# A change to a kernel

A Trainium2 kernel in Tile. Each change is traced through the code before it is run; then its result is given, and at the end why.

## The inputs

From the reference program:

~~~python
D_MODEL = 1024
BATCH = 1
SEQ = 256
DEPTH = 2
GRID_W = 64
CTX_LEN = 256
HEAD_DIM = 64
BRANCH_WIDTH = 256
N_BRANCH = 4
A_HEADS = 4
A_KV_HEADS = 2
A_GROUP = A_HEADS // A_KV_HEADS
Q_BLOCK = 128
ROPE_THETA = 10000.0
B_HEADS = 4
B_KEY_DIM = 64
B_VAL_DIM = 64
B_CHUNK = 64
C_GROUPS = 4
C_GROUP_DIM = BRANCH_WIDTH // C_GROUPS
C_WINDOWS = (2, 4, 8, 16)
D_HEADS = 4
NA_WIN_R = 8
NA_WIN_C = 16
D_FF = 2816
N_MOD = 9
EPS = 1e-6
ATTN_SCALE = HEAD_DIM ** -0.5
IN_SPLITS = (
    A_HEADS * HEAD_DIM, A_KV_HEADS * HEAD_DIM, A_KV_HEADS * HEAD_DIM,
    B_HEADS * B_KEY_DIM, B_HEADS * B_KEY_DIM, B_HEADS * B_KEY_DIM, B_HEADS * B_VAL_DIM, B_HEADS * B_VAL_DIM,
    BRANCH_WIDTH,
    D_HEADS * HEAD_DIM, D_HEADS * HEAD_DIM, D_HEADS * HEAD_DIM,
    N_BRANCH * D_MODEL,
)
IN_WIDTH = sum(IN_SPLITS)
kernel_name = 'hybrid_prefix_dit_block'
_drawn_inputs = setup_inputs
def setup_inputs(seed: int = 0) -> dict:
    key = jax.random.key(seed)
    ks = jax.random.split(key, 26)
    L, D = DEPTH, D_MODEL
    def w(k, shape, fan_in, gain=1.0):
        return jax.random.normal(k, shape, jnp.float32) * (gain * fan_in ** -0.5)
    def g(k, shape):
        return 1.0 + 0.02 * jax.random.normal(k, shape, jnp.float32)
    def nrm(k, shape, s):
        return s * jax.random.normal(k, shape, jnp.float32)
    return {
        'x': nrm(ks[0], (BATCH, SEQ, D), 1.0),
        'c': nrm(ks[1], (BATCH, D), 1.0),
        'ctx': nrm(ks[2], (BATCH, CTX_LEN, D), 1.0),
        'c_ctx': nrm(ks[3], (D,), 1.0),
        'w_ada': w(ks[4], (L, D, N_MOD * D), D, 0.5),
        'b_ada': nrm(ks[5], (L, N_MOD * D), 0.01),
        'ffn1_norm': g(ks[6], (L, D)),
        'ffn1_w_gate': w(ks[7], (L, D, D_FF), D),
        'ffn1_w_up': w(ks[8], (L, D, D_FF), D),
        'ffn1_w_down': w(ks[9], (L, D_FF, D), D_FF),
        'mix_norm': g(ks[10], (L, D)),
        'w_in': w(ks[11], (L, D, IN_WIDTH), D),
        'a_q_norm': g(ks[12], (L, HEAD_DIM)),
        'a_k_norm': g(ks[13], (L, HEAD_DIM)),
        'b_lb_logits': nrm(ks[14], (L, 2, B_HEADS * B_KEY_DIM), 0.5),
        'b_o_norm': g(ks[15], (L, B_VAL_DIM)),
        'c_w_group': w(ks[16], (L, C_GROUPS, C_GROUP_DIM, C_GROUP_DIM), C_GROUP_DIM),
        'c_scale': g(ks[17], (L, BRANCH_WIDTH)),
        'd_rel_bias': nrm(ks[18], (L, D_HEADS, 2 * NA_WIN_R - 1, 2 * NA_WIN_C - 1), 0.1),
        'w_branch': w(ks[19], (L, N_BRANCH, BRANCH_WIDTH, D), BRANCH_WIDTH),
        'w_out': w(ks[20], (L, D, D), D),
        'ffn2_norm': g(ks[21], (L, D)),
        'ffn2_w_gate': w(ks[22], (L, D, D_FF), D),
        'ffn2_w_up': w(ks[23], (L, D, D_FF), D),
        'ffn2_w_down': w(ks[24], (L, D_FF, D), D_FF),
        'final_norm': g(ks[25], (D,)),
    }
def setup_inputs(seed=0):
    import zlib
    import numpy as np
    out = dict(_drawn_inputs(seed))
    spreads = {}
    factors = {'b_ada': 4.082,
     'ffn1_norm': 8.0,
     'mix_norm': 6.706,
     'a_q_norm': 8.0,
     'a_k_norm': 8.0,
     'b_o_norm': 8.0,
     'c_scale': 8.0,
     'd_rel_bias': 52.833,
     'ffn2_norm': 8.0,
     'final_norm': 7.899}
    for name, (base, spread) in spreads.items():
        noise = np.random.default_rng([zlib.crc32(name.encode()), seed]).standard_normal(out[name].shape)
        drawn = base * np.exp(spread * noise) if base else spread * noise
        out[name] = jnp.asarray(drawn.astype(out[name].dtype))
    for name, factor in factors.items():
        out[name] = (out[name] * factor).astype(out[name].dtype)
    return out
~~~

## The kernel

This version passes the check below. Parts that the changes do not touch are left out, as marked.

~~~python
from contextlib import ExitStack
from itertools import chain
import numpy as np
import concourse.bass as bass
import concourse.tile as tile
from concourse import mybir
from concourse._compat import with_exitstack
F32 = mybir.dt.float32
F32R = mybir.dt.float32r
U8 = mybir.dt.uint8
AF = mybir.ActivationFunctionType
ALU = mybir.AluOpType
AX = mybir.AxisListType
P = 128
L = 2
D = 1024
NK = D // P
T = 256
TT = 2 * T
HALF = ((0, T), (T, TT))
FF = 2816
NFC = FF // P
FH = NFC // 2
EPS = 1e-6
NEG = -1e30
COLD = ("00 10 a 20 a 01 11 a 21 a a 30 31 02 12 a 22 a 03 13 a 23 32 33 a a a 04 14 24 05 15 25 a 34 35 "
        "06 16 26 07 17 27 36 37").split()
RATE_FIRST, RATE_NEXT = 1.0, 0.62
O_AQ, O_AK, O_AV, O_BQ, O_BF, O_BB, O_BI, O_BG, O_C, O_DQ, O_DK, O_DV, O_G = (
    0, 256, 384, 512, 768, 1024, 1280, 1536, 1792, 2048, 2304, 2560, 2816)
U_BF, U_BQ, U_BI, U_AQ, U_AK, U_AV, U_DQ, U_DK, U_DV, U_BG, U_C = 0, 4, 6, 8, 10, 11, 12, 14, 16, 18, 20
N_UNITS = 22
C_BADA, C_N1, C_NM, C_N2, C_NF, C_QG, C_KG, C_OG, C_CS, C_LB, C_END = (
    0, 72, 80, 88, 96, 104, 105, 106, 107, 109, 117)
LINE = 32
PLACES = {(0, C_N1): (28, NK * TT + LINE, (28, 12)), (0, C_NM): (28, NK * TT + LINE, None),
          (0, C_N2): (28, NK * TT + LINE, (28, 12)), (1, C_N1): (28, NK * TT + LINE, (28, 12)),
          (1, C_NM): (16, NK * TT + TT, None), (1, C_N2): (16, NK * TT + TT, (48, 0))}
def ada_chunks(s):
    return (2 * s, 2 * s + 1, NK + 2 * s, NK + 2 * s + 1) if s < 4 else tuple(range(4 * s, 4 * s + 4))
class Net:
    def __init__(self, ctx, tc, ins, out):
        self.ctx, self.tc, self.nc, self.i, self.out = ctx, tc, tc.nc, ins, out
        self.n = 0
        pool = lambda name, **kw: ctx.enter_context(tc.tile_pool(name=name, **kw))
        self.cp = pool("const", bufs=1)
        self.wp = pool("weights", bufs=4)
        self.tp = pool("temps", bufs=2)
        self.ps = pool("psum", bufs=1, space=bass.MemoryType.PSUM)
        self.fill = self.apool = None
        self.steady, self.due = False, 0.0
    def mm(self, name="mm"):
        return self.ps.tile([P, TT], F32, tag="mm", bufs=3, name=name)
    def aux(self, name="aux"):
        return self.ps.tile([P, TT], F32, tag="aux", bufs=4, name=name)
    def split(self, src, hi, lo, on_act=True):
        nc = self.nc
        if on_act:
            nc.scalar.copy(hi, src)
        else:
            nc.vector.tensor_copy(hi, src)
        nc.vector.tensor_tensor(out=lo, in0=src, in1=hi.bitcast(F32), op=ALU.subtract)
    def unit(self, src, width=NK * P, pool=None, bufs=4):
        nc = self.nc
        pool = pool or self.wp
        raw = self.wp.tile([P, NK * P], F32, tag="raw", bufs=4, name="raw")
        hi = pool.tile([P, NK * P], F32R, tag="whi", bufs=bufs, name="whi")
        lo = pool.tile([P, NK * P], F32R, tag="wlo", bufs=bufs, name="wlo")
# ... lines 69 to 71 left out
        while self.due >= 1:
            self.due -= 1
            self.pump()
        return hi, lo
    def mm3(self, ps, w, xh, xl, ks, c0, c1, first=True, last=True, k0=0):
        nc = self.nc
        hi, lo = w
        n = len(ks)
        for j, k in enumerate(ks):
            wh = hi[:, (k0 + j) * P:(k0 + j + 1) * P]
            wl = lo[:, (k0 + j) * P:(k0 + j + 1) * P]
            a, b = xh[:, k, c0:c1], xl[:, k, c0:c1]
            nc.tensor.matmul(ps, wh, a, start=first and j == 0, stop=False)
            nc.tensor.matmul(ps, wh, b, start=False, stop=False)
            nc.tensor.matmul(ps, wl, a, start=False, stop=last and j == n - 1)
    def group(self, ws, pss, c0, c1, mid=iter(()), ks=range(NK), marks=(3, 5)):
        nc = self.nc
        for k in ks:
            if k in marks:
                next(mid, None)
            a, b = self.xh[:, k, c0:c1], self.xl[:, k, c0:c1]
            for (hi, lo), ps in zip(ws, pss):
                wh, wl = hi[:, k * P:(k + 1) * P], lo[:, k * P:(k + 1) * P]
                nc.tensor.matmul(ps, wh, a, start=k == 0, stop=False)
                nc.tensor.matmul(ps, wl, a, start=False, stop=False)
                nc.tensor.matmul(ps, wh, b, start=False, stop=k == NK - 1)
    def warm(self, func, after):
        self.nc.scalar.activation(self.junk, after, func)
    def pump(self):
        if self.fill and next(self.fill, None) is None:
            self.fill = None
    def consts(self):
        nc, cp, i = self.nc, self.cp, self.i
        self.x = cp.tile([P, NK, TT], F32, name="x")
        self.xs = cp.tile([P, 2 * NK * TT + TT + LINE], F32R, name="xs")
        self.cv = cp.tile([P, NK, 2], F32, name="cv")
        self.cols = [cp.tile([P, C_END], F32, name=f"cols{l}") for l in range(L)]
        self.mats = cp.tile([P, 3, P], F32, name="mats")
        self.ident, self.perm, self.bones = (self.mats[:, j] for j in range(3))
        for k in range(0, NK, 2):
            nc.sync.dma_start(self.x[:, k:k + 2], i["xT"][:, k:k + 2])
            if k == 0:
                nc.sync.dma_start(self.cv, i["cv"])
        nc.sync.dma_start(self.cols[0], i["cols"][0])
        self.eps = cp.tile([P, 1], F32, name="eps")
        nc.vector.memset(self.eps, EPS)
        self.junk = cp.tile([P, 1], F32, name="junk")
        self.warm(AF.Silu, self.eps)
        self.ones = cp.tile([P, P], F32, name="ones")
        nc.vector.memset(self.ones, 1.0)
        self.sil = cp.tile([P, NK, 32], F32, name="sil")
        nc.gpsimd.memset(self.sil, 0.0)
        nc.scalar.activation(self.sil[:, :, 0:2], self.cv, AF.Silu)
        self.pick = cp.tile([P, 32], F32, name="pick")
        nc.gpsimd.memset(self.pick, 0.0)
        for r in range(2):
            nc.gpsimd.memset(self.pick[64 * r:64 * r + 64, r:r + 1], 1.0)
        self.mod = [cp.tile([P, 72, 2], F32, name=f"mod{l}") for l in range(L)]
        self.have = [set() for _ in range(L)]
        ps = [self.aux("stat")[:, :T] for _ in range(2)]
        for k in range(NK):
            for r in range(2):
                sq = self.tp.tile([P, TT], F32, tag="nt", bufs=1, name="sq")[:, :T] if r else self.tp.tile(
                    [P, T], F32, tag="sq", name="sq")
                x = self.x[:, k, r * T:(r + 1) * T]
                if r:
                    nc.vector.tensor_tensor(out=sq, in0=x, in1=x, op=ALU.mult)
                else:
                    nc.scalar.activation(sq, x, AF.Square)
                nc.tensor.matmul(ps[r], self.ones, sq, start=k == 0, stop=k == NK - 1)
        self.rstd = {r: self.tp.tile([P, T], F32, tag="rstd", name="rstd") for r in range(2)}
        for r in range(2):
            nc.scalar.activation(self.rstd[r], ps[r], AF.Sqrt, scale=1.0 / D, bias=self.eps)
            nc.vector.reciprocal(self.rstd[r], self.rstd[r])
    def place(self, l, phase):
        h, d, o = PLACES[l, phase]
        self.xh, self.xl = (self.xs[:, a:a + NK * TT].rearrange("p (k t) -> p k t", t=TT) for a in (h, h + d))
        return o
    def keep_warm(self, n):
        ps = self.ps.tile([P, TT], F32, tag="ada", bufs=1, name="warm")
        for _ in range(n):
            self.nc.tensor.matmul(ps[:, :P], self.ones, self.ones, start=True, stop=True)
    def more_consts(self):
        nc, cp, i = self.nc, self.cp, self.i
        nc.sync.dma_start(self.cols[1], i["cols"][1])
        nc.sync.dma_start(self.mats, i["mats"])
        self.amask = cp.tile([P, 7, P], U8, name="amask")
        t = self.amask.rearrange("p a b -> p (a b)")
        r = self.wp.tile([P, NK * P], F32, tag="raw", bufs=4, name="craw")[:, :t.shape[1]]
        nc.sync.dma_start(r, i["amask"].rearrange("p a b -> p (a b)"))
        nc.gpsimd.tensor_copy(t, r)
    def bounds(self, pool):
        nc, cp = self.nc, self.cp
        lb = pool.tile([P, L, 4], F32, name="lb")
        e = pool.tile([P, 2, 4], F32, name="lbe")
        m = self.tp.tile([P, 4], F32, tag="rs", name="lbm")
        lg = self.cols[0][:, C_LB:C_LB + 8].rearrange("p (l h) -> p l h", l=2)
        nc.vector.tensor_tensor(out=m, in0=lg[:, 0], in1=lg[:, 1], op=ALU.max)
        for l in range(L):
            nc.vector.tensor_tensor(out=e[:, l], in0=lg[:, l], in1=m, op=ALU.subtract)
        nc.scalar.activation(e, e, AF.Exp)
        nc.vector.tensor_tensor(out=m, in0=e[:, 0], in1=e[:, 1], op=ALU.add)
        nc.vector.reciprocal(m, m)
        for l in range(L):
            nc.vector.tensor_tensor(out=e[:, l], in0=e[:, l], in1=m, op=ALU.mult)
        nc.vector.tensor_tensor(out=lb[:, 0], in0=e[:, 0], in1=e[:, 0], op=ALU.subtract)
        nc.vector.tensor_tensor(out=lb[:, 1], in0=e[:, 0], in1=e[:, 1], op=ALU.add)
        nc.vector.tensor_tensor(out=lb[:, 1], in0=lb[:, 1], in1=e[:, 0], op=ALU.subtract)
        self.fa = cp.tile([P, L, 4], F32, name="fa")
        self.fb = cp.tile([P, L, 4], F32, name="fb")
        nc.vector.tensor_scalar(out=self.fa, in0=lb, scalar1=-0.5, scalar2=0.5, op0=ALU.mult, op1=ALU.add)
        nc.vector.tensor_tensor(out=self.fb, in0=lb, in1=self.fa, op=ALU.add)
    def ada_load(self, l, s, k2, raw=None):
        if raw is None:
            raw = self.wp.tile([P, NK * P], F32, tag="raw", bufs=4, name="araw")
        self.nc.sync.dma_start(raw, self.i["wada"][l, s, k2])
        return raw.rearrange("p (k n) -> p k n", n=512)
    def ada_done(self, l, s, ps):
        nc = self.nc
        t = self.tp.tile([P, T], F32, tag="sq", name="adat")[:, :P]
        nc.vector.transpose(t, ps[:, :P])
        t = t.rearrange("p (b r) -> p b r", r=32)
        for j, m in enumerate(ada_chunks(s)[::2]):
            nc.vector.tensor_tensor(
                out=self.mod[l][:, m:m + 2], in0=t[:, 2 * j:2 * j + 2, 0:2],
                in1=self.cols[l][:, C_BADA + m:C_BADA + m + 2].unsqueeze(2).broadcast_to([P, 2, 2]), op=ALU.add)
            self.have[l] |= {m, m + 1}
    def ada_pe(self, l, s, ws, ps):
        nc = self.nc
        for k in range(NK):
            for g in range(4):
                nc.tensor.matmul(ps[32 * g:32 * g + 32, :P], self.sil[:, k], ws[k // 2][:, k % 2, g * P:(g + 1) * P],
                                 start=k == 0, stop=k == NK - 1, tile_position=(0, 32 * g))
            if k % 2 and k < NK - 1:
                yield True
        self.ada_done(l, s, ps)
    def ada(self, l, first):
        nc = self.nc
        for s in range(first, 18):
            self.within = True
            acc = [self.apool.tile([P, 512], F32, tag=f"aacc{r}", name="aacc") for r in range(2)]
# ... lines 213 to 225 left out
            ps = self.ps.tile([P, TT], F32, tag="ada", bufs=1, name="ada")
            t = self.apool.tile([P, 512], F32, tag="afold", name="afold")
# ... lines 228 to 237 left out
    def mods(self, l, j):
        while not set(range(j * NK, (j + 1) * NK)) <= self.have[l]:
            assert self.fill
            self.pump()
        return self.mod[l][:, j * NK:(j + 1) * NK]
    def gain(self, l, j, col):
        g = self.tp.tile([P, NK, 2], F32, tag="gain", name="gain")
        c = self.cols[l][:, col:col + NK].unsqueeze(2).broadcast_to([P, NK, 2])
        self.nc.vector.scalar_tensor_tensor(out=g, in0=self.mods(l, j), scalar=1.0, in1=c, op0=ALU.add, op1=ALU.mult)
        return g
    def gate(self, l, j):
        g = self.tp.tile([P, NK, 2], F32, tag="gate", name="gate")
        self.nc.vector.tensor_scalar(out=g, in0=self.mods(l, j), scalar1=0.5, scalar2=None, op0=ALU.mult)
        return g
    def fresh(self, segs):
        self.acc = {r: self.tp.tile([P, T], F32, tag="acc", name="acc") for r in segs}
        self.rstd = {}
    def square(self, m, r):
        nc = self.nc
        c0, c1 = HALF[r]
        x = self.x[:, m, c0:c1]
        if m == 0:
            nc.scalar.activation(self.acc[r], x, AF.Square)
        else:
            sq = self.tp.tile([P, T], F32, tag="sq", name="sq")
            nc.scalar.activation(sq, x, AF.Square)
            nc.vector.tensor_tensor(out=self.acc[r], in0=self.acc[r], in1=sq, op=ALU.add)
    def rms(self, ps, segs=(0, 1)):
        nc = self.nc
        a, b = 2 * segs[0], 2 * segs[-1] + 2
        s = self.tp.tile([P, 4], F32, tag="rs", name="rs")
        nc.scalar.activation(s[:, a:b], ps[:, a:b], AF.Sqrt, scale=1.0 / D, bias=self.eps)
        nc.vector.reciprocal(s[:, a:b], s[:, a:b])
        return lambda: self.spread(s, segs)
    def spread(self, s, segs):
        nc = self.nc
        ps = self.aux("spread")
        for r in segs:
            for j in range(2 * r, 2 * r + 2):
                nc.tensor.matmul(ps[:, j * P:(j + 1) * P], s[:, j:j + 1].broadcast_to([P, P]), self.ident,
                                 start=True, stop=True)
            self.rstd[r] = self.tp.tile([P, T], F32, tag="rstd", name="rstd")
            nc.scalar.copy(self.rstd[r], ps[:, r * T:(r + 1) * T])
    def stat(self, *segs):
        ps = self.aux("stat")
        for r in segs:
            for j in range(2 * r, 2 * r + 2):
                self.nc.tensor.matmul(ps[:, j:j + 1], self.acc[r][:, j % 2 * P:(j % 2 + 1) * P], self.ones[:, 0:1],
                                      start=True, stop=True)
        return self.rms(ps, segs)
    def apply(self, g, sh, r, ks=range(NK)):
        nc = self.nc
        c0, c1 = HALF[r]
        for j, k in enumerate(ks):
            if j % 2 == 0:
                pair = self.tp.tile([P, TT], F32, tag="nt", bufs=1, name="nt")
            t = pair[:, j % 2 * T:j % 2 * T + T]
            nc.vector.scalar_tensor_tensor(out=t, in0=self.x[:, k, c0:c1], scalar=g[:, k, r:r + 1], in1=self.rstd[r],
                                           op0=ALU.mult, op1=ALU.mult)
            hi = self.xh[:, k, c0:c1]
            nc.scalar.activation(hi, t, AF.Identity, bias=sh[:, k, r:r + 1])
            nc.vector.scalar_tensor_tensor(out=self.xl[:, k, c0:c1], in0=t, scalar=sh[:, k, r:r + 1],
                                           in1=hi.bitcast(F32), op0=ALU.add, op1=ALU.subtract)
    def update(self, ps, m, g, r, p0=0, sums=False):
        c0, c1 = HALF[r]
        x = self.x[:, m, c0:c1]
        self.nc.vector.scalar_tensor_tensor(out=x, in0=ps[:, p0:p0 + T], scalar=g[:, m, r:r + 1], in1=x,
                                            op0=ALU.mult, op1=ALU.add)
        if sums:
            self.square(m, r)
    def early(self, l):
        nc = self.nc
        g = self.gain(l, 7, C_N2)
        sh = self.mods(l, 6)
        hi = self.xh[:, :, T - 2:T]
        nc.scalar.copy(hi, sh)
        nc.vector.tensor_tensor(out=self.xl[:, :, T - 2:T], in0=sh, in1=hi.bitcast(F32), op=ALU.subtract)
        return g
    def early_chunk(self, g, m):
        nc = self.nc
        x = self.x[:, m, :T]
        hi = self.xh[:, m, T:TT]
        nc.scalar.mul(hi, x, g[:, m, 0:1])
        nc.vector.scalar_tensor_tensor(out=self.xl[:, m, T:TT], in0=x, scalar=g[:, m, 0:1], in1=hi.bitcast(F32),
                                       op0=ALU.mult, op1=ALU.subtract)
    def last_chunks(self, mm, gate, segs, g=None):
        self.warm(AF.Sqrt, self.acc[0][:, 0:1])
        for r in segs:
            c0, c1 = HALF[r]
            for m in (NK - 2, NK - 1):
                ps = self.mm("last")
                mm(m, ps[:, :T], c0, c1, self.stat_steps(0) if r == 1 and m == NK - 2 else iter(()))
                self.update(ps, m, gate, r, 0, True)
                if g is not None:
                    self.early_chunk(g, m)
        if len(segs) == 1 and g is None:
            self.stat(0)()
    def stat_steps(self, r):
        spread = self.stat(r)
        yield
        spread()
        yield
# ... lines 340 to 353 left out
    def early_units(self, ws, l, hp, hh, hl):
        nc = self.nc
        pss = [self.mm(), self.mm(), self.mm(), self.aux()]
        self.group(ws, [p[:, :T + 2] for p in pss], T - 2, TT, self.stat_steps(0), marks=(1, 3))
        g = self.gain(l, 7, C_N2)
        self.apply(g, self.mods(l, 6), 0)
        for c in range(2):
            s, u = (hp.tile([P, TT], F32, tag="sg", bufs=2, name="sg") for _ in range(2))
            b = self.tp.tile([P, 2], F32, tag="eb", name="eb")
            for j, t in enumerate((s, u)):
                ps = pss[2 * c + j]
                nc.vector.tensor_copy(b[:, j:j + 1], ps[:, 0:1])
                nc.vector.tensor_tensor(out=t[:, :T], in0=ps[:, 2:T + 2], in1=self.rstd[0], op=ALU.mult)
            nc.scalar.activation(s[:, :T], s[:, :T], AF.Silu, bias=b[:, 0:1])
            nc.vector.scalar_tensor_tensor(out=s[:, :T], in0=u[:, :T], scalar=b[:, 1:2], in1=s[:, :T],
                                           op0=ALU.add, op1=ALU.mult)
            self.split(s[:, :T], hh[:, c, :T], hl[:, c, :T])
    def hidden(self, hp, off):
        return tuple(hp.tile([P, FH * TT + pad], F32R, tag=t, name=t)[:, a:a + FH * TT].rearrange(
            "p (f t) -> p f t", t=TT) for t, pad, a in zip(("hh", "hl"), (48, 16), off))
    def cold_units(self, wgu, hp, evac, off):
        nc = self.nc
        gain = self.tp.tile([P, NK, 2], F32, tag="gain", name="gain")
        free = []
        def loads(j):
            ws = []
            for k2 in range(NK // 2):
                n = NK // 2 * j + k2
                if n % 5 == 0:
                    t = hp.tile([P, FH, TT], F32, tag=("hh", "hl")[n // 5 % 2], name="aspace")
                    t = t.rearrange("p a b -> p (a b)")
                    free.extend(t[:, q * NK * P:(q + 1) * NK * P] for q in range(5))
                ws.append(self.ada_load(0, j, k2, free.pop(0)))
            return ws
        pss = [self.mm(), self.mm(), self.mm(), self.aux()]
        aw = [loads(0)]
        def ada(j):
            ps = self.aux("ada") if j % 2 else self.ps.tile([P, TT], F32, tag="ada", bufs=1, name="ada")
            yield from self.ada_pe(0, j, aw[j], ps)
            mod = self.mod[0]
            c = self.cols[0][:, C_N1 + 2 * j:C_N1 + 2 * j + 2].unsqueeze(2).broadcast_to([P, 2, 2])
            nc.vector.scalar_tensor_tensor(out=gain[:, 2 * j:2 * j + 2], in0=mod[:, NK + 2 * j:NK + 2 * j + 2],
                                           scalar=1.0, in1=c, op0=ALU.add, op1=ALU.mult)
            for k in (2 * j, 2 * j + 1):
                for r in range(2):
                    self.apply(gain, mod, r, (k,))
            yield True
        for _ in ada(0):
            pass
        self.keep_warm(8)
        ws = [self.unit(wgu[u // 2, u % 2]) for u in range(4)]
        aw += [loads(j) for j in range(1, 4)]
        steps = chain.from_iterable(ada(j) for j in range(1, 4))
        for item in COLD:
            if item == "a":
                next(steps, None)
            else:
                u, k = int(item[0]), int(item[1])
                self.group(ws[u:u + 1], pss[u:], 0, TT, ks=(k,))
        hh, hl = self.hidden(hp, off)
        for j in range(2):
            evac(pss[2 * j], pss[2 * j + 1], hh, hl, j, 0, TT)
        self.more_consts()
        return hh, hl
    def ffn(self, l, wgu, wd, col, mods, segs, rate=0, whole=False, cold=False):
        nc, tc = self.nc, self.tc
        n = T * len(segs)
        gate = None
        off = self.place(l, col)
        with tc.tile_pool(name=f"ffn{col}_{l}", bufs=1) as hp:
            hp.tile([P, LINE // 2], F32, name="pad")
            self.apool, self.rate = hp, rate
            def evac(pg, pu, hh, hl, c, c0, c1):
                w = c1 - c0
                s = hp.tile([P, TT], F32, tag="sg", bufs=2, name="sg")
                nc.scalar.activation(s[:, :w], pg[:, :w], AF.Silu)
                nc.vector.tensor_tensor(out=s[:, :w], in0=s[:, :w], in1=pu[:, :w], op=ALU.mult)
                self.split(s[:, :w], hh[:, c, c0:c1], hl[:, c, c0:c1])
            for f in range(2):
                c = 0
                if cold and f == 0:
                    hh, hl = self.cold_units(wgu[l], hp, evac, off)
                    c = 2
                    self.steady = True
                else:
                    hh, hl = self.hidden(hp, off)
                while c < FH:
                    if f == 0 and c == 0:
                        def first(r, j0, pss):
                            for j in range(0, len(pss), 2):
                                evac(pss[j], pss[j + 1], hh, hl, c + (j0 + j) // 2, *HALF[r])
                        ws = [self.unit(wgu[l, c + j // 2, j % 2]) for j in range(4)]
                        if len(segs) == 1:
                            self.early_units(ws, l, hp, hh, hl)
                        else:
                            self.first_units(ws, l, col, mods[0], mods[1], segs, lambda r: (
# ... lines 450 to 454 left out
                    pg, pu = self.mm("pg"), self.mm("pu")
                    pool = hp if f == 0 and c == 2 else None
                    for j, p in ((0, pg), (1, pu)):
                        self.mm3(p[:, :n], self.unit(wgu[l, f * FH + c, j], NK * P, pool), self.xh, self.xl, range(NK), 0, n)
                    evac(pg, pu, hh, hl, c, 0, n)
                    c += 1
                if gate is None:
                    gate = self.gate(l, mods[2])
                if f == 1:
                    self.fresh(segs)
                def down(m, ps, c0, c1, mid=iter(()), ws=[None] * NK):
                    if ws[m] is None:
                        pool = hp if f == 1 and m >= NK - 2 else None
                        ws[m] = (self.unit(wd[l, f, m, :, :6 * P], 6 * P, pool),
                                 self.unit(wd[l, f, m, :, 6 * P:], (FH - 6) * P, pool))
                    self.mm3(ps, ws[m][0], hh, hl, range(6), c0, c1, last=False)
                    next(mid, None)
                    self.mm3(ps, ws[m][1], hh, hl, range(6, 9), c0, c1, first=False, last=False)
                    next(mid, None)
                    self.mm3(ps, ws[m][1], hh, hl, range(9, FH), c0, c1, first=False, k0=3)
                for m in range(NK - 2 * f):
                    ps = self.mm("pd")
# ... lines 477 to 484 left out
    def proj(self, l, u, n):
        ps = self.mm("proj")
        self.mm3(ps[:, :n], self.unit(self.i["win"][l, u]), self.xh, self.xl, range(NK), 0, n)
        return ps
    def proj_tok(self, l, u, out):
        nc = self.nc
        ws = [self.unit(self.i["win"][l, u + j]) for j in range(2)]
        for t2 in range(2):
# ... lines 493 to 503 left out
            yield True
    def head_rstd(self, sq, src, n, scale):
        nc = self.nc
        nc.scalar.activation(sq[:, :n], src[:, :n], AF.Square)
        ps = self.aux("hstat")
        nc.tensor.matmul(ps[:, :n], self.bones, sq[:, :n], start=True, stop=True)
        nc.scalar.activation(sq[:, :n], ps[:, :n], AF.Sqrt, scale=scale, bias=self.eps)
        nc.vector.reciprocal(sq[:, :n], sq[:, :n])
    def head_rms(self, sq, src, n):
        nc = self.nc
        nt = n // P
        nc.scalar.activation(sq[:, :n], src[:, :n], AF.Square)
        ps = self.aux("hstat")
        for j in range(nt):
            nc.tensor.matmul(ps[:, 2 * j:2 * j + 2], sq[:, j * P:(j + 1) * P], self.bones[:, 0:P:64],
                             start=True, stop=True)
        s = self.tp.tile([P, 8], F32, tag="hs", name="hs")
        nc.scalar.activation(s[:, :2 * nt], ps[:, :2 * nt], AF.Sqrt, scale=1.0 / 64, bias=self.eps)
        nc.vector.reciprocal(s[:, :2 * nt], s[:, :2 * nt])
        ps = self.aux("hspread")
        for j in range(nt):
            for h in range(2):
                nc.tensor.matmul(ps[64 * h:64 * h + 64, j * P:(j + 1) * P],
                                 s[:, 2 * j + h:2 * j + h + 1].broadcast_to([P, 64]), self.ident,
                                 start=True, stop=True)
        return ps
    def qk(self, tmp, src, n, gcol, out, rope):
        nc = self.nc
        rstd = tmp("rstd")
        nc.scalar.copy(out[:, :n], src[:, :n])
        ps = self.head_rms(rstd, out, n)
        nc.vector.scalar_tensor_tensor(out=out[:, :n], in0=out[:, :n], scalar=gcol, in1=ps[:, :n],
                                       op0=ALU.mult, op1=ALU.mult)
        ps = self.aux("swap")
        nc.tensor.matmul(ps[:, :T], self.perm, out[:, :T], start=True, stop=True)
        t = rstd[:, :T]
        nc.vector.tensor_tensor(out=t, in0=ps[:, :T], in1=rope[:, 1], op=ALU.mult)
        nc.vector.tensor_tensor(out=out[:, :T], in0=out[:, :T], in1=rope[:, 0], op=ALU.mult)
        nc.vector.tensor_tensor(out=out[:, :T], in0=out[:, :T], in1=t, op=ALU.add)
    def score_parts(self, pool, q, k, n, ks=None):
        nc = self.nc
        qs = [pool.tile([P, TT], F32R, tag=f"qs{h}", name="qs") for h in range(2)]
        ql = [pool.tile([P, TT], F32R, tag="ql", name="ql"), self.tp.tile([P, TT], F32R, tag="nt", bufs=1, name="ql")]
        for h in range(2):
            nc.gpsimd.memset(ql[h][64 - 64 * h:128 - 64 * h, :n].bitcast(F32), 0.0)
        new = ks is None
        if new:
            ks = [pool.tile([P, TT], F32R, tag=f"ks{h}", name="ks") for h in range(2)]
        for h in range(2):
            own, other = slice(64 * h, 64 * h + 64), slice(64 - 64 * h, 128 - 64 * h)
            nc.scalar.copy(qs[h][own, :n], q[own, :n])
            if new:
                nc.scalar.copy(ks[h][own], k[own])
            nc.scalar.copy(qs[h][other, :n], q[own, :n])
            if new:
                nc.vector.tensor_tensor(out=ks[h][other], in0=k[own], in1=ks[h][own].bitcast(F32), op=ALU.subtract)
            nc.vector.tensor_tensor(out=ql[h][own, :n], in0=q[own, :n], in1=qs[h][own, :n].bitcast(F32), op=ALU.subtract)
        return qs, ql, ks
    def attend(self, pool, tmp, first, second, v, n, bias, bo):
        nc = self.nc
        items = [(c, qt) for c in range(2) for qt in range(n // P)]
        po, ps, pts = {}, {}, {}
        qs, ql, ks = first
        for i in range(len(items) + 2):
            if i >= 2:
                c, qt = items[i - 2]
                if qt == 0:
                    po[c] = self.ps.tile([P, TT], F32, tag="ada", bufs=1, name="attno")
# ... lines 572 to 591 left out
            if i < len(items):
                c, qt = items[i]
                k0 = 0 if qt < 2 else T
                w = TT - k0
                db = bias(c, qt) if bias is not None and qt < 2 else None
                ss, ps[i] = [], []
                for h in range(2):
                    sc = self.aux("s")
                    qc = slice(qt * P, (qt + 1) * P)
                    nc.tensor.matmul(sc[:, :w], qs[h][:, qc], ks[h][:, k0:], start=True, stop=False)
                    nc.tensor.matmul(sc[:, :w], ql[h][:, qc], ks[h][:, k0:], start=False, stop=True)
                    ss.append(sc)
                for h in range(2):
                    sc = ss[h]
                    if db is not None:
                        nc.vector.tensor_tensor(out=sc[:, :T], in0=sc[:, :T], in1=db[:, h], op=ALU.subtract)
                    m = pool.tile([P, 2], F32, tag="am", bufs=4, name="am")
# ... lines 609 to 614 left out
                if (c, qt) == (0, n // P - 1):
                    qs, ql, ks = second()
            yield True
    def hgrn(self, pool, f, q, vtok, n, ob):
# ... lines 619 to 621 left out
        k = pool.tile([P, 2, TT], F32, tag="bk", name="bk")
        nc.vector.tensor_scalar(out=k, in0=f, scalar1=-1.0, scalar2=1.0, op0=ALU.mult, op1=ALU.add)
        ad = [pool.tile([P, 4, P], F32, tag=f"bad{h}", name="bad") for h in range(2)]
        ao = [f[:, h].rearrange("p (g t) -> p g t", t=P) for h in range(2)]
        def half(a, w, rows, j, b):
            return a[rows, :, :w].rearrange("p h (m two b) -> p h m two b", two=2, b=b)[:, :, :, j]
        def zeroed(lev):
            b = 1 << lev
            qz = pool.tile([P, 2, TT], F32, tag="bqz", name="bqz")
            for rows, j in ((up, 1), (dn, 0)):
                nc.gpsimd.memset(half(qz, n, rows, 1 - j, b), 0.0)
                nc.scalar.copy(half(qz, n, rows, j, b), half(q, n, rows, j, b))
            return qz
        def scores(x, cross=0):
            pss = []
            for h in range(2):
                ps = self.aux("blev")
                for g in range(ng):
                    nc.tensor.matmul(ps[:, g * P:(g + 1) * P], k[:, h, g * P:(g + 1) * P],
                                     x[:, h, (g ^ cross) * P:((g ^ cross) + 1) * P], start=True, stop=True)
                pss.append(ps[:, :n].rearrange("p (g t) -> p g t", t=P))
            return pss
        yield True
        pss = scores(q)
# ... lines 646 to 651 left out
        for lev in range(8):
            b = 1 << lev
            pss = scores(qz, int(b == P))
            def grow(a, w, rows, j):
                t = half(f, w, rows, 1 - j, b)[:, :, :, 0:1].broadcast_to([64, 2, w // (2 * b), b])
                v = half(a, w, rows, j, b)
                nc.vector.tensor_tensor(out=v, in0=v, in1=t, op=ALU.mult)
            grow(q, n, up, 1)
            grow(q, n, dn, 0)
            if b < P:
                qz = zeroed(lev + 1)
                for h in range(2):
                    if b >= 32:
                        for j in range(P // b):
                            ks, qs = slice(b * j, b * j + b), slice(b * (j ^ 1), b * (j ^ 1) + b)
                            nc.scalar.copy(ad[h][ks, :ng, qs], pss[h][ks, :, qs])
                        continue
                    nc.vector.copy_predicated(ad[h][:, :ng], self.amask[:, lev].unsqueeze(1).broadcast_to([P, ng, P]),
# ... lines 670 to 679 left out
        axs = pool.tile([P, 2, TT], F32, tag="bqz", name="bax")
# ... lines 681 to 689 left out
        for g in range(ng):
            terms = [(g, lambda h: ad[h][:, g]), (g ^ 1, lambda h: ao[h][:, g ^ 1])]
            if g < 2:
                terms += [(2, lambda h: ax[h][:, 0, g * P:(g + 1) * P]), (3, lambda h: ax[h][:, 1, g * P:(g + 1) * P])]
            for j, (vt, a) in enumerate(terms):
                for h in range(2):
                    nc.tensor.matmul(po[64 * h:64 * h + 64, g * P:(g + 1) * P], vtok(h, vt), a(h),
                                     start=j == 0, stop=j == len(terms) - 1)
        nc.scalar.copy(ob[:, :n], po[:, :n])
        yield True
    def mix(self, l, segs):
        nc, tc, i = self.nc, self.tc, self.i
        n = T * len(segs)
        ns = len(segs)
        cols = self.cols[l]
        self.place(l, C_NM)
        with tc.tile_pool(name=f"mix{l}", bufs=1) as mp:
            acc = mp.tile([P, NK, TT], F32, tag="macc", name="macc")
            if l == 0:
                self.bounds(mp)
            def tmp(name, shape=(P, TT)):
                return bp.tile(list(shape), F32, tag="t", bufs=5, name=name)
            def branch():
                return (mp.tile([P, 2, TT], F32R, tag="bh", bufs=2, name="bh"),
                        mp.tile([P, 2, TT], F32R, tag="bl", bufs=2, name="bl"))
            def merge(b, bo, first=False):
                for m in range(NK):
                    if m % 4 == 0:
                        w = self.unit(i["wbr"][l, b, m // 4])
                    ps = self.mm("gate")
                    self.mm3(ps[:, :n], self.unit(i["wgate"][l, b, m]), self.xh, self.xl, range(NK), 0, n)
                    g = mp.tile([P, TT], F32, tag="g", bufs=2, name="g")
                    nc.scalar.activation(g[:, :n], ps[:, :n], AF.Tanh, scale=0.5)
                    ps = self.mm("pb")
                    self.mm3(ps[:, :n], w, bo[0], bo[1], (0, 1), 0, n, k0=2 * (m % 4))
                    t = acc[:, m, :n] if first else g[:, :n]
                    nc.vector.scalar_tensor_tensor(out=t, in0=g[:, :n], scalar=1.0, in1=ps[:, :n],
                                                   op0=ALU.add, op1=ALU.mult)
                    if not first:
                        nc.vector.tensor_tensor(out=acc[:, m, :n], in0=acc[:, m, :n], in1=t, op=ALU.add)
                    yield m
            def recurrence(hp, obs):
                f = bp.tile([P, 2, TT], F32, tag="bf", name="bf")
                q = bp.tile([P, 2, TT], F32, tag="bq", name="bq")
                def forget(j, ps, c0, c1):
                    h = 2 * hp + j
                    t = f[:, j, c0:c1]
                    nc.scalar.activation(t, ps, AF.Tanh, scale=0.5)
                    nc.vector.tensor_scalar(out=t, in0=t, scalar1=self.fa[:, l, h:h + 1],
                                            scalar2=self.fb[:, l, h:h + 1], op0=ALU.mult, op1=ALU.add)
                def query(ps, c0, c1):
                    for j in range(2):
                        src = ps[64 * j:64 * j + 64]
                        nc.scalar.mul(q[0:64, j, c0:c1], src, 0.125)
                        nc.scalar.mul(q[64:128, j, c0:c1], src, 0.125)
                if hp == 0:
                    ws = [self.unit(i["win"][l, u]) for u in (U_BF, U_BF + 1, U_BQ)]
                    def first(r, j0, pss):
                        for j, ps in enumerate(pss, j0):
                            if j < 2:
                                forget(j, ps[:, :T], *HALF[r])
                            else:
                                query(ps[:, :T], *HALF[r])
                    self.first_units(ws, l, C_NM, 3, 4, (0, 1), lambda r: [
                        (self.mm if r == 0 else self.aux)("first") for _ in range(3 if r in segs else 2)], first, 1)
                else:
# ... lines 756 to 759 left out
                ob = bp.tile([P, TT], F32, tag=f"bob{hp}", name="bob")
# ... lines 761 to 763 left out
            def pooling(bc):
                W = T + 16
# ... lines 766 to 768 left out
                for c in range(2):
# ... lines 770 to 775 left out
                    def add(o, x, lo, d0, d1, rows):
                        nc.vector.tensor_tensor(out=o[rows, :ns, lo:W - lo], in0=x[rows, :ns, lo + d0:W - lo + d0],
                                                in1=x[rows, :ns, lo + d1:W - lo + d1], op=ALU.add)
# ... lines 779 to 788 left out
                    yield True
                    pc = self.aux("pool")
                    for r in range(ns):
                        nc.tensor.matmul(pc[:, r * T:(r + 1) * T], wg[:, c], z[:, r, 8:8 + T], start=True, stop=True)
# ... lines 793 to 797 left out
            def start(name, gen):
                sides[name] = gen
            def advance(name):
                if name in sides and next(sides[name], None) is None:
                    del sides[name]
            def drain(name):
                while name in sides:
                    advance(name)
            def rounds(gen, rest=""):
                for j, _ in enumerate(gen):
                    for name in list(sides):
                        if name != rest or j % 2:
                            advance(name)
            with tc.tile_pool(name=f"br{l}", bufs=1) as bp:
                bv = bp.tile([P, 4, T], F32, tag="bv", name="bv")
                obs = []
                def attention_a(ba):
                    rope = bp.tile([P, 2, T], F32, tag="db", name="rope")
                    nc.sync.dma_start(rope, i["rope"])
                    gq = bp.tile([P, 1], F32, tag="gq", name="gq")
                    nc.vector.tensor_scalar(out=gq, in0=cols[:, C_QG:C_QG + 1], scalar1=-0.125, scalar2=None,
                                            op0=ALU.mult)
                    aq = [tmp("aq"), bp.tile([P, TT], F32, tag="q1", name="aq")]
# ... lines 821 to 834 left out
                    av = bp.tile([P, 4, P], F32, tag="v", name="av")
# ... lines 836 to 838 left out
                def attention_d(bd):
                    dq = [tmp("dq"), bp.tile([P, TT], F32, tag="q1", name="dq")]
                    dk = [tmp("dk"), bp.tile([P, TT], F32, tag="k1", name="dk")]
# ... lines 842 to 848 left out
                    dv = bp.tile([P, 4, T], F32, tag="v", name="dv")
                    yield from self.proj_tok(l, U_DV, dv)
                    def bias(c, t):
                        db = bp.tile([P, 2, T], F32, tag="db", name="db")
                        nc.sync.dma_start(db, i["dbias"][l, c, t])
                        return db
                    start("D", self.attend(bp, tmp, part, lambda: self.score_parts(bp, dq[1], dk[1], n),
                                           lambda c, h, t: dv[:, t, (2 * c + h) * 64:(2 * c + h + 1) * 64], n, bias, bd))
                def readout(bb):
# ... lines 858 to 863 left out
                    for c in range(2):
                        ps = self.proj(l, U_BG + c, n)
                        t = mp.tile([P, TT], F32, tag="g", bufs=2, name="bg")
# ... lines 867 to 891 left out
            with tc.tile_pool(name=f"mg{l}", bufs=1) as gp:
                mh = gp.tile([P, NK, TT], F32R, tag="mh", name="mh")
                ml = gp.tile([P, NK, TT], F32R, tag="ml", name="ml")
# ... lines 895 to 899 left out
                def out(m, ps, c0, c1, mid=iter(()), ws=[None] * NK):
                    if ws[m] is None:
                        ws[m] = self.unit(i["wout"][l, m], NK * P, *((gp, 2) if m >= NK - 2 else ()))
                    self.mm3(ps, ws[m], mh, ml, range(3), c0, c1, last=False)
                    next(mid, None)
                    self.mm3(ps, ws[m], mh, ml, range(3, 6), c0, c1, first=False, last=False, k0=3)
                    next(mid, None)
                    self.mm3(ps, ws[m], mh, ml, range(6, NK), c0, c1, first=False, k0=6)
                for m in range(NK - 2):
                    ps = self.mm("po")
                    out(m, ps[:, :n], 0, n)
                    for r in segs:
                        self.update(ps, m, gate, r, r * T, True)
                    if g is not None:
                        self.early_chunk(g, m)
                self.last_chunks(out, gate, segs, g)
    def run(self):
        nc, i = self.nc, self.i
        self.consts()
        for l in range(L):
            last = l == L - 1
            segs = (0,) if last else (0, 1)
            if l == 0:
                self.fill = self.ada(0, 4)
            self.ffn(l, i["wgu1"], i["wd1"], C_N1, (0, 1, 2), (0, 1), RATE_NEXT if l else RATE_FIRST, True, l == 0)
            self.mix(l, segs)
            if l == 0:
                self.fill = self.ada(1, 0)
            self.ffn(l, i["wgu2"], i["wd2"], C_N2, (6, 7, 8), segs, RATE_NEXT)
        o = self.out.rearrange("(k p) t -> p k t", p=P)
        for k2 in range(NK // 2):
            y = self.wp.tile([P, NK * P], F32, tag="raw", bufs=4, name="y")[:, :TT].rearrange("p (k t) -> p k t", t=T)
# ... lines 932 to 942 left out
def tile_hybrid_backbone(ctx: ExitStack, tc: tile.TileContext, ins, out):
    Net(ctx, tc, ins, out).run()
def _constants():
# ... lines 946 to 962 left out
    pinv = np.zeros((P, 2, T), f)
    for g, w in enumerate((2, 4, 8, 16)):
        lo = np.clip(t - w // 2, 0, T)
        hi = np.clip(t - w // 2 + w, 0, T)
        pinv[(g % 2) * 64:(g % 2) * 64 + 64, g // 2] = f(1) / (hi - lo).astype(f)
    return {"mats": np.stack([ident, perm, bones], 1), "rope": rope, "amask": amask, "pinv": pinv}
def _layout(a):
    a = {k: np.asarray(v) for k, v in a.items()}
    o = _constants()
    C = np.ascontiguousarray
    def col(v):
        return np.swapaxes(v.reshape(*v.shape[:-1], -1, P), -1, -2)
    def units(w):
        return w.reshape(w.shape[0] // P, P, -1, P).transpose(2, 1, 0, 3)
    tok = np.concatenate([a["x"][0], a["ctx"][0]], 0)
    o["xT"] = C(tok.T.reshape(NK, P, TT).transpose(1, 0, 2))
# ... lines 979 to 1003 left out
    for l in range(L):
        w = a["w_in"][l]
        hcols = lambda off, h: off + 64 * h + ar(64)
        two = lambda x, y: np.concatenate([x, y])
        u = []
        feat = lambda cs: u.append(units(w[:, cs])[0].reshape(P, NK * P))
        def tokm(off):
            v = w[:, off:off + 256].reshape(2, 4, P, 256).transpose(0, 2, 1, 3).reshape(2, P, 1024)
            u.extend([v[0], v[1]])
        for h in range(4):
# ... lines 1014 to 1020 left out
        feat(O_AV + ar(P))
        for off in (O_DQ, O_DK):
            for k in range(2):
                feat(off + k * P + ar(P))
        tokm(O_DV)
        for off in (O_BG, O_C):
# ... lines 1027 to 1045 left out
def kernel(**inputs):
# ... lines 1047 to 1051 left out
    for name, v in arrays.items():
        feed[f"in_{name}"] = v
        ins[name] = nc.dram_tensor(f"in_{name}", v.shape, mybir.dt.from_np(v.dtype), kind="ExternalInput").ap()
    out = nc.dram_tensor("out_T", (D, T), F32, kind="ExternalOutput").ap()
# ... lines 1056 to 1060 left out
~~~

## The check

Each version is built for the chip and then run in the instruction-level simulator with its race detector on. The run must end, and the outputs must be finite and agree with the reference within bounds. A version can fail by a data race, a semaphore race, a deadlock, NaN or inf, wrong values, a read of memory that it has not written, or a refusal by the build. The simulator fills memory that was never written with NaN and refuses most reads of bytes that still belong to an earlier tile. Tile gives a tile its slot at its first write; tiles of one tag take their slots in the order in which the code first writes them, while other ready work may be reordered; a deadlock over slots is found when the kernel is built.

## Change 1, to the kernel above

~~~diff
--- before.py
+++ after.py
@@ -33,9 +33,9 @@
 C_BADA, C_N1, C_NM, C_N2, C_NF, C_QG, C_KG, C_OG, C_CS, C_LB, C_END = (
     0, 72, 80, 88, 96, 104, 105, 106, 107, 109, 117)
 LINE = 32
-PLACES = {(0, C_N1): (28, NK * TT + LINE, (28, 12)), (0, C_NM): (28, NK * TT + LINE, None),
-          (0, C_N2): (28, NK * TT + LINE, (28, 12)), (1, C_N1): (28, NK * TT + LINE, (28, 12)),
-          (1, C_NM): (16, NK * TT + TT, None), (1, C_N2): (16, NK * TT + TT, (48, 0))}
+PLACES = {(0, C_N1): (60, NK * TT + LINE, (28, 12)), (0, C_NM): (60, NK * TT + LINE, ((28, 60), (28, 60))),
+          (0, C_N2): (60, NK * TT + LINE, (28, 12)), (1, C_N1): (60, NK * TT + LINE, (28, 12)),
+          (1, C_NM): (80, NK * TT, ((0, 0), (64, 64))), (1, C_N2): (80, NK * TT, (112, 0))}
 def ada_chunks(s):
     return (2 * s, 2 * s + 1, NK + 2 * s, NK + 2 * s + 1) if s < 4 else tuple(range(4 * s, 4 * s + 4))
 class Net:
@@ -103,7 +103,8 @@
     def consts(self):
         nc, cp, i = self.nc, self.cp, self.i
         self.x = cp.tile([P, NK, TT], F32, name="x")
-        self.xs = cp.tile([P, 2 * NK * TT + TT + LINE], F32R, name="xs")
+        self.xs = cp.tile([P, 2 * NK * TT + 5 * LINE], F32R, name="xs")
+        self.nt = None
         self.cv = cp.tile([P, NK, 2], F32, name="cv")
         self.cols = [cp.tile([P, C_END], F32, name=f"cols{l}") for l in range(L)]
         self.mats = cp.tile([P, 3, P], F32, name="mats")
@@ -131,8 +132,7 @@
         ps = [self.aux("stat")[:, :T] for _ in range(2)]
         for k in range(NK):
             for r in range(2):
-                sq = self.tp.tile([P, TT], F32, tag="nt", bufs=1, name="sq")[:, :T] if r else self.tp.tile(
-                    [P, T], F32, tag="sq", name="sq")
+                sq = self.half() if r else self.tp.tile([P, T], F32, tag="sq", name="sq")
                 x = self.x[:, k, r * T:(r + 1) * T]
                 if r:
                     nc.vector.tensor_tensor(out=sq, in0=x, in1=x, op=ALU.mult)
@@ -147,6 +147,11 @@
         h, d, o = PLACES[l, phase]
         self.xh, self.xl = (self.xs[:, a:a + NK * TT].rearrange("p (k t) -> p k t", t=TT) for a in (h, h + d))
         return o
+    def half(self):
+        if self.nt is None:
+            self.nt, self.nth = self.tp.tile([P, TT], F32, tag="nt", bufs=1, name="nt"), T
+        self.nth = T - self.nth
+        return self.nt[:, self.nth:self.nth + T]
     def keep_warm(self, n):
         ps = self.ps.tile([P, TT], F32, tag="ada", bufs=1, name="warm")
         for _ in range(n):
@@ -288,10 +293,8 @@
     def apply(self, g, sh, r, ks=range(NK)):
         nc = self.nc
         c0, c1 = HALF[r]
-        for j, k in enumerate(ks):
-            if j % 2 == 0:
-                pair = self.tp.tile([P, TT], F32, tag="nt", bufs=1, name="nt")
-            t = pair[:, j % 2 * T:j % 2 * T + T]
+        for k in ks:
+            t = self.half()
             nc.vector.scalar_tensor_tensor(out=t, in0=self.x[:, k, c0:c1], scalar=g[:, k, r:r + 1], in1=self.rstd[r],
                                            op0=ALU.mult, op1=ALU.mult)
             hi = self.xh[:, k, c0:c1]
@@ -370,7 +373,7 @@
             self.split(s[:, :T], hh[:, c, :T], hl[:, c, :T])
     def hidden(self, hp, off):
         return tuple(hp.tile([P, FH * TT + pad], F32R, tag=t, name=t)[:, a:a + FH * TT].rearrange(
-            "p (f t) -> p f t", t=TT) for t, pad, a in zip(("hh", "hl"), (48, 16), off))
+            "p (f t) -> p f t", t=TT) for t, pad, a in zip(("hh", "hl"), (112, 16), off))
     def cold_units(self, wgu, hp, evac, off):
         nc = self.nc
         gain = self.tp.tile([P, NK, 2], F32, tag="gain", name="gain")
@@ -544,6 +547,7 @@
         nc = self.nc
         qs = [pool.tile([P, TT], F32R, tag=f"qs{h}", name="qs") for h in range(2)]
         ql = [pool.tile([P, TT], F32R, tag="ql", name="ql"), self.tp.tile([P, TT], F32R, tag="nt", bufs=1, name="ql")]
+        self.nt = None
         for h in range(2):
             nc.gpsimd.memset(ql[h][64 - 64 * h:128 - 64 * h, :n].bitcast(F32), 0.0)
         new = ks is None
@@ -702,16 +706,19 @@
         n = T * len(segs)
         ns = len(segs)
         cols = self.cols[l]
-        self.place(l, C_NM)
+        off = self.place(l, C_NM)
         with tc.tile_pool(name=f"mix{l}", bufs=1) as mp:
             acc = mp.tile([P, NK, TT], F32, tag="macc", name="macc")
             if l == 0:
                 self.bounds(mp)
             def tmp(name, shape=(P, TT)):
                 return bp.tile(list(shape), F32, tag="t", bufs=5, name=name)
+            turn = 1
             def branch():
-                return (mp.tile([P, 2, TT], F32R, tag="bh", bufs=2, name="bh"),
-                        mp.tile([P, 2, TT], F32R, tag="bl", bufs=2, name="bl"))
+                nonlocal turn
+                turn = 1 - turn
+                pair = [mp.tile([P, 2 * TT + 2 * LINE], F32R, tag=t, bufs=2, name=t) for t in ("bh", "bl")]
+                return tuple(t[:, a:a + 2 * TT].rearrange("p (c t) -> p c t", t=TT) for t, a in zip(pair, off[turn]))
             def merge(b, bo, first=False):
                 for m in range(NK):
                     if m % 4 == 0:
~~~

### Trace

1. The diff, hunk by hunk.
- `PLACES`: new element offsets of `xh` and `xl` inside `self.xs`. The third entry becomes a pair of pairs for the two `C_NM` phases, and `(112, 0)` for `(1, C_N2)`.
- `consts`: `self.xs` goes from 8736 to 8352 elements, and `self.nt = None` is added. The r=1 squares take `self.half()` instead of a new tile of tag `nt` each time.
- `half` is a new method: one tile of tag `nt` (bufs=1), whose halves alternate.
- `apply` takes `t = self.half()` for every k.
- `hidden`: the pad of `hh` goes from 48 to 112.
- `score_parts`: `self.nt = None` follows its own tile of tag `nt`.
- `mix`: `off` is kept. `branch` makes flat tiles of 1088 elements under tags `bh` and `bl` (bufs=2) and returns views at `off[turn]`.

2. Bounds in `xs`. The views are `a:a + NK * TT` for `a in (h, h + d)`, with NK * TT = 4096.
For h=60, d=4128, `xh` is [60, 4156) and `xl` is [4188, 8284). For h=80, d=4096, `xh` is [80, 4176) and `xl` is [4176, 8272). The tile has 8192 + 160 = 8352 elements, so both fit. The adjacent views in layer 1 do not overlap, since `xh` ends at 4176, exactly where `xl` begins.
Every start is a whole number of 4-byte elements, which is the operand alignment that the Trainium skill's SBUF page asks for.

3. Do data written under one placement get read under another? `early` and `early_chunk` write `self.xh[:, :, T - 2:T]` and `self.xh[:, m, T:TT]` during the mix of layer 1, under `(1, C_NM)`. The following `ffn` calls `self.place(l, col)` with `(1, C_N2)`, and `early_units` reads `self.group(ws, ..., T - 2, TT, ...)` through the new views.
That would read other bytes if the two entries differed. They are `(80, NK * TT, ...)` and `(80, NK * TT, ...)`, so the addresses agree.
At the other phase changes the printed `cold_units` calls `apply` after `place`, and so do `early_units` and `mix`. Part of `first_units` is left out. Where places do differ, (1, C_N1) at 60 to (1, C_NM) at 80, the new writes overlap old reads of the same tile `xs`. Tile tracks those as write-after-read over the tile's access history.

4. `hidden`. `hh` has 11 × 512 + 112 = 5744 elements, and a=112 ends at 112 + 5632 = 5744. With a=28 it ends at 5660. `hl` has 5648, with a=12 ending at 5644 and a=0 at 5632. All are inside.
The `aspace` tiles of the same tags stay at 5632 elements and are cut into five pieces of 1024, ending at 5120.

5. Space. `xs` gives back 384 × 4 = 1536 B per partition for the whole kernel. In the ffn pools `hh` takes 64 × 4 = 256 B more. In the mix pools `bh` and `bl`, two slots each, take 4 × 64 × 4 = 1024 B more. Both peaks fall, by 1280 B and 512 B.
The new sizes 33408 B and 4352 B are multiples of 128, so padding cannot turn the mix figure round. `hh` goes from 22720 to 22976 B, the same 64 B past a multiple of 128 before and after.

6. `half`, first trips in `consts`. With `self.nt` None, the tile is made and `self.nth` is T, then T − T = 0, so the view is [0:256). The second call (k=1) gives [256:512), the third [0:256) again. After eight calls `nth` is 256, so the first `apply` starts at 0.
At the third call, VectorE's `nc.vector.tensor_tensor(out=sq, in0=x, in1=x, op=ALU.mult)` overwrites what the matmul of k=0 reads. Formerly a slot release stood between them. Could the write overtake the matmul? It is now a write-after-read on overlapping bytes of one live tile, and Tile emits the semaphore for that. No raw semaphore or critical section surrounds it.

7. `half` in `apply`. For each k, VectorE writes t, ScalarE reads t in `nc.scalar.activation(hi, t, AF.Identity, ...)`, and VectorE reads t and `hi`. Two trips later the same half is rewritten, and the write must wait for ScalarE's read two trips earlier, again a tracked dependency.
`apply` never yields, so no view outlives its trip. In `cold_units` the calls with `ks=(k,)` alternate r=0 and r=1 and thus alternate halves. Each trip writes all 256 columns of its half before reading them, so nothing unwritten is read.

8. Slot cycle over tag `nt`. The tile from `consts` stays current through the applies until `score_parts` makes `self.tp.tile([P, TT], F32R, tag="nt", ...)`. With bufs=1 the `ql` tile's first write needs every accessor of the old tile to finish.
Is there an access of the old tile later in the code than that first write? `self.nt = None` stands right after the allocation and before the `memset` that writes it first, and the next `half()` makes a new tile. Every accessor of the old tile is therefore earlier in code order.
The reverse case, a new `nt` while `ql[1]` still has readers to come, would need an `apply` between `score_parts` and the end of its scores. The printed `apply` calls stand in `cold_units` and `early_units`, in ffn phases. `first_units` may hold more; its body is left out. Its mix call is in `recurrence` for `hp == 0`, at the phase's start, where `xh` must be filled before any projection.
The second `score_parts` of an attend, through `second()`, finds `self.nt` None already and makes its tile as before. Whether left-out parts of `attend`, `pooling` or `readout` use tag `nt` cannot be told.

9. `branch`. `turn` starts at 1, and the first call makes it 0. Four branches give 0, 1, 0, 1, so `off[turn]` is always a pair. `nonlocal turn` finds `turn = 1` in `mix`, bound before any call.
Ends: 60 + 1024 = 1084 and 64 + 1024 = 1088, against a tile of 1088.
Does the view serve its readers? `merge` passes `bo[0], bo[1]` to `mm3`, which takes `xh[:, k, c0:c1]`; the view has shape [128, 2, 512], as before. The `bitcast` in `split` acts on a slice, just as it does for the rearranged `hh` views. The offsets are constant for a given tile, so writer and reader use the same view. Left-out writers in `attend`, `pooling` and `readout` receive the same pair.

10. Names. `self.half` is separate from the local `half` in `hgrn` and the constant `HALF`. `self.nt` is separate from the local `nt` in `head_rms`. `off` and `turn` have no other printed binding in `mix`; parts of it are left out.

11. Weighing. No printed line yields a fault. Bounds hold, space falls, and the two placements that must agree do agree. The riskiest new access is the reuse of the long-lived `nt` tile around `score_parts`, which `self.nt = None` closes before the first write of the `ql` tile. Were a fault to show, it would most likely be a slot deadlock from an unseen use of tag `nt`. The forecast is a pass.

Verdict before the run: it passes the check (chance of passing: 88 in 100).

### Result

The version passed the check. It also gave the right result on a Trainium2 chip.

## Why change 1 passed

A near version was refused by the build:

~~~text
ValueError: Not enough space for pool "br0" with 58.78125 kb per partition, max_allocated=0 in MemoryType.SB. There was 55.71875 kb per partition left
  Pool allocated at kernel.py:815
  line 1061, in kernel: tile_hybrid_backbone(tc, ins, out)
~~~

From that version to this one:

~~~diff
--- before.py
+++ after.py
@@ -36,5 +36,5 @@
 PLACES = {(0, C_N1): (60, NK * TT + LINE, (28, 12)), (0, C_NM): (60, NK * TT + LINE, ((28, 60), (28, 60))),
           (0, C_N2): (60, NK * TT + LINE, (28, 12)), (1, C_N1): (60, NK * TT + LINE, (28, 12)),
-          (1, C_NM): (80, NK * TT + TT, ((0, 0), (64, 64))), (1, C_N2): (80, NK * TT + TT, (112, 0))}
+          (1, C_NM): (80, NK * TT, ((0, 0), (64, 64))), (1, C_N2): (80, NK * TT, (112, 0))}
 def ada_chunks(s):
     return (2 * s, 2 * s + 1, NK + 2 * s, NK + 2 * s + 1) if s < 4 else tuple(range(4 * s, 4 * s + 4))
@@ -104,6 +104,6 @@
         nc, cp, i = self.nc, self.cp, self.i
         self.x = cp.tile([P, NK, TT], F32, name="x")
-        self.xs = cp.tile([P, 2 * NK * TT + TT + 3 * LINE], F32R, name="xs")
-        self.nt, self.nth = self.tp.tile([P, TT], F32, name="nt"), T
+        self.xs = cp.tile([P, 2 * NK * TT + 5 * LINE], F32R, name="xs")
+        self.nt = None
         self.cv = cp.tile([P, NK, 2], F32, name="cv")
         self.cols = [cp.tile([P, C_END], F32, name=f"cols{l}") for l in range(L)]
@@ -149,4 +149,6 @@
         return o
     def half(self):
+        if self.nt is None:
+            self.nt, self.nth = self.tp.tile([P, TT], F32, tag="nt", bufs=1, name="nt"), T
         self.nth = T - self.nth
         return self.nt[:, self.nth:self.nth + T]
@@ -545,5 +547,6 @@
         nc = self.nc
         qs = [pool.tile([P, TT], F32R, tag=f"qs{h}", name="qs") for h in range(2)]
-        ql = [pool.tile([P, TT], F32R, tag="ql", name="ql"), self.nt.bitcast(F32R)]
+        ql = [pool.tile([P, TT], F32R, tag="ql", name="ql"), self.tp.tile([P, TT], F32R, tag="nt", bufs=1, name="ql")]
+        self.nt = None
         for h in range(2):
             nc.gpsimd.memset(ql[h][64 - 64 * h:128 - 64 * h, :n].bitcast(F32), 0.0)
~~~

The build refused the near version for SBUF space when pool `br0` opens in the mix of layer 0. Here `self.xs` has 8352 elements, 33408 B per partition, against 34944 B before. The `bh` and `bl` slots add 1024 B, so the peak in that mix falls by 512 B.

The near version was 58.78125 − 55.71875 = 3.0625 KiB short, 3136 B. Its `xs` had `2 * NK * TT + TT + 3 * LINE` = 8800 elements, 1792 B more than here. It needed them because `(1, C_NM)` put `xl` at 80 + 4608, ending at 8784.

It also made `nt` by `self.tp.tile([P, TT], F32, name="nt")` without `bufs=1`. Pool `temps` has `bufs=2`, so two slots of 2048 B stood where one stands here. Together that is 3840 B, which covers the 3136 B and leaves 704 B; neither saving alone is enough. The message gives the pool and the sizes but names no tile, so this split is likely, and each half alone is not run.

The rule, that a tag whose tiles are made without `bufs=` takes the pool's `bufs` slots, comes from the code with Tile's pool semantics; the limit comes from the message.

The single `nt` slot is shared with `ql`, and `self.nt = None` right after that allocation keeps later halves off the old tile.

The trace in hindsight. The forecast was right. Step 5 decided it: the recounted 512 B and 1280 B falls in the two peaks hold, and with step 8 it covers the risks.

Recounted, the bounds in steps 2, 4 and 9 and the half sequence in step 6 also hold. Step 3 is loose in "and so do `early_units` and mix": the printed lines of `mix` call `first_units`, whose body is left out entirely, and no `apply`. Its "Part of `first_units` is left out" is loose too: no line of that method is printed.

Step 8 rested on left-out lines of `first_units`, `attend`, `pooling` and `readout`, and step 9's "Four branches" on unprinted call sites of `branch`. The result settles the doubt over an unseen use of tag `nt` making a slot cycle.

To carry over. When a change makes a temporary long-lived or moves offsets in a large constant tile, add up the tile's new bytes and the slots its tag takes from the pool's default `bufs`, then check the fullest moment at which pools are open.
